# A change to a kernel

A Trainium2 kernel in raw Bass. Each change is traced through the code before it is run; then its result is given, and at the end why.

## The inputs

From the reference program:

~~~python
D_MODEL = 1024
BATCH = 1
SEQ = 256
DEPTH = 2
DEC_BATCH = 8
DEC_SEQ = 1
PAST_LEN = 1024
PAGE_SIZE = 128
N_EVEN = (DEPTH + 1) // 2
N_ODD = DEPTH // 2
MIX_WIDTH = D_MODEL
CONV_CH = MIX_WIDTH // 2
CONV_GROUPS = 8
CONV_W = 3
SGU_CH = MIX_WIDTH // 2
SGU_GROUPS = 4
SGU_GROUP_CH = SGU_CH // SGU_GROUPS
CHUNK = 128
N_HEADS = 16
HEAD_DIM = MIX_WIDTH // N_HEADS
N_KV_HEADS = 4
GROUP = N_HEADS // N_KV_HEADS
ROPE_DIM = HEAD_DIM // 4
ROPE_THETA = 500000.0
IDX_HEADS = 8
IDX_DIM = 64
IDX_ROPE_DIM = IDX_DIM // 4
TOPK_MAX = 256
Q_BLOCK = 64
D_FF = 256 * ((8 * D_MODEL // 3 + 255) // 256)
N_EXPERTS = 8
TOP_K = 2
D_EXPERT = D_MODEL
ALPHA = (2 * DEPTH) ** 0.25
BETA = (8 * DEPTH) ** -0.25
LN_EPS = 1e-5
EVEN_IN = 3 * CONV_CH + 2 * SGU_CH
EVEN_SPLITS = [CONV_CH, 2 * CONV_CH, 3 * CONV_CH, 3 * CONV_CH + SGU_CH]
Q_END = N_HEADS * HEAD_DIM
K_END = Q_END + N_KV_HEADS * HEAD_DIM
V_END = K_END + N_KV_HEADS * HEAD_DIM
QI_END = V_END + IDX_HEADS * IDX_DIM
~~~

The reference program's inputs, by name, type and shape:

~~~text
x_prompt: float32 [1, 256, 1024]
x_sample: float32 [8, 1, 1024]
cache_k: float32 [1, 80, 128, 4, 64]
cache_v: float32 [1, 80, 128, 4, 64]
cache_kidx: float32 [1, 80, 128, 64]
state_conv: float32 [1, 8, 2, 512]
page_table: int32 [8, 8]
ln1_g: float32 [2, 1024]
ln1_b: float32 [2, 1024]
ln2_g: float32 [2, 1024]
ln2_b: float32 [2, 1024]
w_in_even: float32 [1, 1024, 2560]
conv_w: float32 [1, 3, 512]
sgu_ln_g: float32 [1, 512]
sgu_ln_b: float32 [1, 512]
sgu_w: float32 [1, 4, 128, 128]
sgu_b: float32 [1, 4, 128]
w_out_even: float32 [1, 1024, 1024]
ffn_w1: float32 [1, 1024, 2816]
ffn_w3: float32 [1, 1024, 2816]
ffn_w2: float32 [1, 2816, 1024]
w_in_odd: float32 [1, 1024, 2120]
w_out_odd: float32 [1, 1024, 1024]
router_w: float32 [1, 1024, 8]
router_b: float32 [1, 8]
moe_w1: float32 [1, 8, 1024, 1024]
moe_w3: float32 [1, 8, 1024, 1024]
moe_w2: float32 [1, 8, 1024, 1024]
~~~

## The kernel

This version passes the check below. Parts that the changes do not touch are left out, as marked.

~~~python
from contextlib import ExitStack
import numpy as np
import concourse.bass as bass
from concourse import mybir
F32 = mybir.dt.float32
I32 = mybir.dt.int32
U32 = mybir.dt.uint32
ALU = mybir.AluOpType
ACT = mybir.ActivationFunctionType
AX = mybir.AxisListType.X
P = 128
D = 1024
KD = D // P
TP, TS = 256, 8
T = TP + TS
CH = 512
FF = 2816
KF = FF // P
NE = 8
CAP = 96
NT = CAP // 32
ROUNDS = -(-(TP + TS) // CAP)
MAXP = NE + 2 * (TP + TS) // CAP
PAST, PAGE = 1024, 128
NPOOL = 80
NPG = PAST // PAGE
RUN = 8
TOPK_P, TOPK_S = 64, 256
ALPHA = 4.0 ** 0.25
EPS = 1e-5
NEG = -1e30
TAKEN = -3e38
NSLOT = 6
NB = 4
V_LN1G, V_LN1B, V_LN2G, V_LN2B, V_SG, V_SB, V_CW, NVEC = 0, 16, 32, 48, 64, 68, 72, 84
QI, KI, KK, VV, QQ = 0, 4, 5, 7, 9
ROPED = [QI, QI + 1, QI + 2, QI + 3, KI, KK, KK + 1] + [QQ + c for c in range(KD)]
class Count:
    def __init__(self, sem):
        self.sem, self.base, self.k, self.phase = sem, 0, 0, 0
    def inc(self, ins, by=1):
        ins.then_inc(self.sem, by)
        self.k += by
        return self.base + self.k
    def enter(self, i, per):
        self.start, self.per = self.base + self.k, per
        self.base, self.k, self.phase = self.start + i * per, 0, self.start
    def leave(self, n):
        assert self.k == self.per, (self.k, self.per)
        self.base, self.k = 0, self.start + n * self.per
        self.phase = 0
def build(nc, x_prompt, x_sample, cache_k, cache_v, cache_kidx, state_conv, page_table,
# ... lines 53 to 57 left out
    with ctx:
        ctx.enter_context(nc.allow_non_contiguous_dma(reason="small tables and packed vectors"))
        def sb(name, shape, dt=F32):
            return ctx.enter_context(nc.sbuf_tensor(name, shape, dt))
        def sem(name):
            return ctx.enter_context(nc.semaphore(name))
        slot = [sb(f"slot{i}", [P, 4096]) for i in range(NSLOT)]
        xw = sb("xw", [P, KD, T + 2])
        rw = sb("rw", [P, KD, T + 2])
        xT, rT = xw[:, :, 0:T], rw[:, :, 0:T]
        sqT = sb("sqT", [P, KD, T])
        hT = sb("hT", [P, KF, T])
        yT = sb("yT", [P, KD, T])
        scr = sb("scr", [P, 6144])
        cache = sb("cache", [P, 2048])
        square = sb("square", [P, 5, P])
        rope = sb("rope", [P, 2, T])
        pick = sb("pick", [8, P])
# ... lines 76 to 123 left out
        mx8p = sb("mx8p", [P, 8])
        ident = square[:, 0, :]
        rot = square[:, 1, :]
        swap = square[:, 2, :]
        before = square[:, 3, :]
        all1 = square[:, 4, :]
        ps = [ctx.enter_context(nc.psum_tensor(f"ps{i}", [P, 512], F32)) for i in range(8)]
        xtok = scr[:, 0:2048].rearrange("p (t d) -> p t d", t=2)
# ... lines 132 to 146 left out
        S = [scr[:, 2048 + 1024 * i:3072 + 1024 * i].rearrange("p (u h s) -> p u h s", u=2, h=2) for i in range(2)]
        PT = [scr[:, 4096 + 1024 * i:5120 + 1024 * i] for i in range(2)]
# ... lines 149 to 151 left out
        X = cache[:, 0:1032]
# ... lines 153 to 157 left out
        SS = slot[1][:, 0:1032]
# ... lines 159 to 171 left out
        KT = [slot[s][:, :].rearrange("p (b j x) -> p b j x", b=4, j=2) for s in (3, 0)]
# ... lines 173 to 194 left out
        def slab(s, k, n):
            return slot[s][:, 0:k * n].rearrange("p (k n) -> p k n", k=k)
# ... lines 197 to 231 left out
        xt_t, xt_copied, rows_stored = sem("xt_t"), sem("xt_copied"), sem("rows_stored")
# ... lines 233 to 249 left out
        S_EIN, S_EOUT, S_UP, S_UPLAST = (0, 1, 2, 3, 4), (5, 0), (1, 2, 3, 4, 5), 0
        S_DOWN, S_OIN, S_OOUT = (1, 2, 3, 4), (5, None, 1, 2, 3), (4, 5)
        EIN_ORDER = (4, 1, 2, 3, 0)
        TURN = (4, 5, 7)
        G_EIN = KD
        MIX_ORDER = ((0, 0), (1, 0), (0, 1), (1, 1), (1, 2), (0, 2), (1, 3), (0, 3))
        G_MIX = G_EIN + 16
        G_EOUT = G_MIX + 8
        G_UP = G_EOUT + KD
        G_DOWN = G_UP + 2 * KF
        G_OIN = G_DOWN + KD
        G_OOUT = G_OIN + 18
        kdim = "(k p) n -> p k n"
        def moe_slab(s):
            if s < 4:
                return slot[s][:, :].rearrange("p (k w n) -> p k w n", k=2, w=2)
            return slab(s, 4, D)
        def up_views(s):
            v = slot[s][:, :].rearrange("p (w k n) -> p w k n", w=2, k=KD)
            return v[:, 0], v[:, 1]
        @block.sync
        def _(sp):
            last = [None] * NSLOT
            def slot_free(s, value):
                if last[s] is not None:
                    sp.wait_ge(group_done, last[s])
                last[s] = value
            def load(s, dst, src):
                sp.dma_start(dst, src).then_inc(slab_in[s], 16)
            sp.dma_start(xtok, x_prompt[0].rearrange("(t p) d -> p t d", p=P)).then_inc(x_in, 16)
            sp.dma_start(xstok, x_sample[:, 0, :]).then_inc(x_in, 16)
            sp.dma_start(square[:], c_square.rearrange("a p q -> p a q")).then_inc(consts_in, 16)
            w = w_in_even[0].rearrange(kdim, p=P)
            for n, (s, c) in enumerate(zip(S_EIN, EIN_ORDER)):
# ... lines 284 to 336 left out
            def load_expert(s, e):
                if s < 4:
                    for w, src in enumerate((moe_w1[0], moe_w3[0])):
                        rows = src[bass.ds(e, 1), 256 * s:256 * s + 256, :]
                        load(s, moe_slab(s)[:, :, w, :], rows.rearrange("e (k p) n -> p (e k) n", p=P))
                else:
                    rows = moe_w2[0][bass.ds(e, 1), CH * (s - 4):CH * (s - 4) + CH, :]
                    load(s, moe_slab(s), rows.rearrange("e (k p) n -> p (e k) n", p=P))
# ... lines 345 to 385 left out
        def _(pool):
            pool.memset(ones[:], 1.0 / D).then_inc(pool_consts, 1)
            pool.memset(one8[:], 1.0).then_inc(pool_consts, 1)
            pool.iota(iota8[:], pattern=[[1, 8]], base=0, channel_multiplier=0,
                      allow_small_or_imprecise_dtypes=True).then_inc(pool_consts, 1)
            pool.iota(iotac[:], pattern=[[1, CAP]], base=1, channel_multiplier=0,
                      allow_small_or_imprecise_dtypes=True).then_inc(pool_consts, 1)
            pool.iota(rowb[:], pattern=[[CAP, NE]], base=-1, channel_multiplier=0,
                      allow_small_or_imprecise_dtypes=True).then_inc(pool_consts, 1)
            pool.memset(eps[:], EPS).then_inc(pool_consts, 1)
            n = 0
# ... lines 397 to 430 left out
            def gather_k(n, j):
                pool.indirect_dma_start(out=kraw[n % 2][j], out_offset=None, in_=krows,
                                        in_offset=off(1 + n // 2, 2 * j + n % 2)).then_inc(k_in[n % 2][j], 16)
            def gather_v(b):
                pool.indirect_dma_start(out=vraw[b], out_offset=None, in_=vrows,
                                        in_offset=off(0, b)).then_inc(v_in[b % 2], 16)
            def cosine(q, group):
                if q < 4:
                    pool.wait_ge(biased, 4)
                else:
                    pool.wait_ge(group_free, G_OIN + group + 1)
                if q >= 2:
                    pool.wait_ge(roped, q - 1)
                n = ROPED[q]
                pool.tensor_tensor((mean, rstd)[q % 2][:], hT[:, n, :], rope[:, 0, :], ALU.mult).then_inc(cosd, 1)
# ... lines 446 to 512 left out
        def _(pe):
# ... lines 514 to 516 left out
            def arrived(s, by=16):
                loads[s].k += by
                pe.wait_ge(slab_in[s], loads[s].base + loads[s].k)
            def bank():
                g = done.base + done.k
                if done.phase + done.k >= NB:
                    pe.wait_ge(group_free, g - (NB - 1))
                return ps[(done.phase + done.k) % NB]
            def group(lhs, rhs, n, m=P, ready=None, mid=None):
                out = bank()[0:m, 0:T]
                for k in range(n):
                    if mid and k == n // 2:
                        mid()
                    if ready:
                        pe.wait_ge(*ready(k))
                    mm = pe.matmul(out, lhs(k), rhs(k), start=(k == 0), stop=(k == n - 1))
                done.inc(mm)
            def stats(c, n, src, sq, ready):
                if c == 0 and got[0]:
                    pe.wait_ge(var_done, got[0])
                pe.wait_ge(*ready)
                squares[0] += 1
                pe.wait_ge(sq_done, squares[0])
                pe.matmul(ps[4][:, 0:T], ones[:], src[:, c, :], start=(c == 0), stop=(c == n - 1))
                mm = pe.matmul(ps[5][:, 0:T], ones[:], sq[:, c, :], start=(c == 0), stop=(c == n - 1))
                if c == n - 1:
                    mm.then_inc(stats_done, 1)
                    got[0] += 1
            squares = [0]
            def strips(c, src, ready):
                if c == 1:
                    pe.wait_ge(var_done, got[0])
                pe.wait_ge(*ready)
                squares[0] += 2
                pe.wait_ge(sq_done, squares[0])
                for a, (v, k) in enumerate(((src, c - 1), (sqT, c - 1), (src, c), (sqT, c))):
                    mm = pe.matmul(ps[4][32 * a:32 * a + 32, 0:T], ones[:, 0:32], v[:, k, :],
                                   start=(c == 1), stop=(c == KD - 1))
                if c == KD - 1:
                    mm.then_inc(strips_done, 1)
            def totals():
                got[0] += 1
                pe.wait_ge(strip_ready, 1)
                pe.wait_ge(part_done, got[0] - 1)
                pe.matmul(ps[4][:, 0:T], strip[:, 0:1].to_broadcast([P, P]), var[:], start=True, stop=True)
                pe.matmul(ps[5][:, 0:T], strip[:, 1:2].to_broadcast([P, P]), var[:], start=True,
                          stop=True).then_inc(stats_done, 1)
            def opening(blocks, raw, scaled, g0, scaled0):
                for i, lhs in enumerate(blocks):
                    out = bank()[:, 0:T + 2]
                    for k in range(KD):
                        if i == 0:
                            if k == KD - 2:
                                strips(KD - 1, raw, (group_free, g0 + KD))
                            pe.wait_ge(rg_done, scaled0 + k + 1)
                        if i == 1 and k == 1:
                            totals()
                        mm = pe.matmul(out, lhs(k), scaled[:, k, :], start=(k == 0), stop=(k == KD - 1))
                    done.inc(mm)
            def turn_rows(c):
                pe.wait_ge(group_free, G_OOUT + c + 1)
                if c >= 3:
                    pe.wait_ge(xt_copied, c - 2)
                for t in range(3):
                    m = P if t < 2 else 8
                    mm = pe.transpose(ps[TURN[c % 3]][0:m, P * t:P * t + P], rT[:, c, P * t:P * t + m], ident)
                mm.then_inc(xt_t, 1)
            def router(h):
                for a in range(4):
                    mm = pe.matmul(ps[6][32 * a:32 * a + 32, 0:T], wrx[:, 4 * h + a, :], rT[:, 4 * h + a, :],
                                   start=(h == 0), stop=(h == 1))
                return mm
# ... lines 589 to 592 left out
            for c in range(KD):
                b = bank()
                for t in range(2):
                    pe.transpose(b[:, P * t:P * t + P], xtok[:, t, P * c:P * c + P], ident)
                done.inc(pe.transpose(b[:, TP:T], xstok[:, P * c:P * c + P], square[0:8, 0, 0:8]))
            pe.wait_ge(group_free, KD)
            for n, s in enumerate(S_EIN[0:4]):
# ... lines 600 to 602 left out
                if n == 1:
                    pe.wait_ge(even_in, 16 * 12)
                    pe.wait_ge(causal_w, 1)
                    pe.wait_ge(pool_consts, 6)
                    pe.transpose(ps[6][:, 0:NVEC], vecraw, square[0:NVEC, 0, 0:NVEC])
                    for c in range(4):
                        mm = pe.transpose(ps[6][:, 128 + 16 * c:144 + 16 * c], str_[:, P * c:P * c + P], square[0:16, 0, 0:16])
                    mm.then_inc(even_t, 1)
                    for g in range(4):
                        mm = pe.transpose(ps[7][:, P * g:P * g + P], wsr[:, g, :], ident)
                    mm.then_inc(even_t, 1)
                    for c in range(4):
                        stats(c, 4, hT[:, 16:20, :], sqT, (group_free, G_EIN + c + 1))
                if n == 3:
                    pe.wait_ge(x_ready, 4)
                    pe.wait_ge(even_tc, 2)
                    for t in range(2):
                        for c in range(4):
                            mm = pe.transpose(ps[6 + t][:, P * c:P * c + P], hT[:, 16 + c, P * t:P * t + P], ident)
                    mm.then_inc(vt_done, 1)
            s = S_EIN[4]
            arrived(s)
            for n, (mix, j) in enumerate(MIX_ORDER):
                if not mix:
                    group(lambda k: slab(s, KD, 512)[:, k, P * j:P * j + P], x, KD)
                else:
                    pe.wait_ge(vt_copied, 1)
                    b = bank()
                    for t in range(2):
                        mm = pe.matmul(b[:, P * t:P * t + P], vtok[:, t, P * j:P * j + P], wsT[:, j, :],
                                       start=True, stop=True)
                    done.inc(mm)
            def tails():
                pe.wait_ge(z_done, 1)
                for c in range(4):
                    mm = pe.transpose(ps[6][0:10, P * c:P * c + P], zlast[:, c, :], ident)
                mm.then_inc(z_t, 1)
                for c in range(4):
                    mm = pe.transpose(ps[7][0:8, P * c:P * c + P], hT[:, 16 + c, TP:T], ident)
                mm.then_inc(z_t, 1)
            mixed = [4 * mix + j for mix, j in MIX_ORDER]
            for n, sl in enumerate(S_EOUT):
                arrived(sl)
                for j in range(4):
# ... lines 647 to 652 left out
                    if c in (2, 4, 6):
                        strips(c - 1, rT, (group_free, G_EOUT + c))
            def up(s, by=32, first=False):
                arrived(s, by)
                for j in range(2):
                    for a, v in enumerate(up_views(s)):
                        ready = (lambda k: (x_ready, 4 + k + 1)) if first and j == 0 and a == 0 else None
                        group(lambda k: v[:, k, P * j:P * j + P], lambda k: rT[:, k, :], KD, ready=ready)
            arrived(S_UP[0], 32)
            a, b = up_views(S_UP[0])
            opening([lambda k, v=v, j=j: v[:, k, P * j:P * j + P] for j in range(2) for v in (a, b)],
                    rT, xw, G_EOUT, 0)
            for n, sl in enumerate(S_UP[1:] + S_UP + (S_UPLAST,)):
                up(sl, first=(n == 0))
            pe.wait_ge(wr_ready, 1)
            pe.matmul(ps[7][:, 0:8], all1, wsum[:, 0, :], start=True, stop=True)
            pe.matmul(ps[7][:, 8:16], all1, wsum[:, 1, :], start=True, stop=False)
            pe.matmul(ps[7][:, 8:16], one8[0:1, :], wrb[:], start=False, stop=True).then_inc(wr_t, 1)
            for i in range(2):
                for pair in range(2):
# ... lines 673 to 675 left out
                    for j in range(2):
# ... lines 677 to 688 left out
                        for a in range(4):
                            mm = pe.transpose(ps[6 + c % 2][:, P * a:P * a + P], kiraw[:, c, P * a:P * a + P], ident)
                        mm.then_inc(ki_t, 1)
            pe.wait_ge(idx_in, 16 * 15)
            turned = []
            def rotate(n, g):
                q = len(turned)
                if q < 4:
                    pe.wait_ge(biased, q + 1)
                else:
                    pe.wait_ge(group_free, G_OIN + g + 1)
                if q:
                    pe.wait_ge(roped, q)
                pe.matmul(ps[4][:, 0:T], rot, hT[:, n, :], start=True, stop=True).then_inc(rot_done, 1)
                turned.append(n)
            def oin(w, j, m=P, ready=None, mid=None):
                group(lambda k: w[:, k, P * j:P * j + m], x, KD, m=m, ready=ready, mid=mid)
            def tally(s):
                pe.wait_ge(ge_done, s + 1)
                pe.wait_ge(mask_in, 48)
                out = ps[7 if s < 4 else 3][:, 288 + s:289 + s]
                pe.matmul(out, bdiag, sst[:, 1:2], start=True, stop=True).then_inc(tally_done, 1)
            def dots(u):
                t, c0 = u // 2, 2 * (u % 2)
                L = P * (t + 1)
                for half in range(2):
                    if u:
                        pe.wait_ge(rel_done, 2 * (u - 1) + half + 1)
                    for c in range(2):
                        mm = pe.matmul(ps[5 + half][:, 256 * c:256 * c + L],
                                       hT[64 * half:64 * half + 64, QI + c0 + c, P * t:P * t + P],
                                       hT[64 * half:64 * half + 64, KI, 0:L], start=True, stop=True)
                    mm.then_inc(dots_done, 1)
            wqi, wkk, wq = slab(5, KD, 512), slab(1, KD, 512), [slab(2, KD, 512), slab(3, KD, 512)]
# ... lines 723 to 734 left out
            for t in range(2):
                pe.transpose(ps[7][:, 192 + 8 * t:200 + 8 * t], wiT[:, P * t:P * t + P], square[0:8, 0, 0:8])
            pe.wait_ge(wrow_done, 1)
            pe.matmul(ps[7][:, 64:192], pick[:], wrow, start=True, stop=True)
            pe.wait_ge(roped, 4)
            pe.matmul(ps[7][:, 0:32].rearrange("p (c b) -> p c b", c=4), swap, hT[:, QI:QI + 4, TP:T],
                      start=True, stop=True).then_inc(prep_done, 1)
            oin(wkk, 2, mid=lambda: rotate(KK, 6))
            pe.wait_ge(roped, 5)
# ... lines 744 to 746 left out
            def sample_dots():
# ... lines 748 to 751 left out
                for half in range(2):
                    for j in range(4):
                        pe.matmul(ps[5 + half][32 * j:32 * j + 32, :], qiB[:, 4 * half + j, :], kiT[:, 4 * half + j, :],
                                  start=True, stop=True)
                for half in range(2):
                    for j in range(4):
                        mm = pe.matmul(ps[7][32 * j:32 * j + 32, 256 + 8 * half:264 + 8 * half],
                                       qiB[0:64, 4 * half + j, :], hT[0:64, KI, TP:T], start=True, stop=True)
                mm.then_inc(sdots_done, 1)
            def sample_scores():
                pe.wait_ge(srel_done, 3)
                for e in range(2):
                    for half in range(2):
                        pe.matmul(ps[5 + e][:, :], wm[:, 2 * half + e, :], relB[:, 512 * half:512 * half + 512],
                                  start=(half == 0), stop=(half == 1))
                for half in range(2):
                    mm = pe.matmul(ps[7][:, 272:280], wm[:, 2 * half, :], relB[:, 1024 + 8 * half:1032 + 8 * half],
                                   start=(half == 0), stop=(half == 1))
                mm.then_inc(sscore_done, 1)
            for i in range(KD):
# ... lines 772 to 776 left out
                if i < 2:
                    dots(2 + i)
                if i == 2:
                    sample_dots()
                if i == 3:
                    sample_scores()
                if i >= 5:
                    tally(i - 5)
                if i == 6:
                    pe.wait_ge(roped, 7)
                    pe.wait_ge(group_free, G_OIN + 10)
                    pe.wait_ge(x_copied, 3)
                    for t in range(2):
                        for c in range(4):
                            mm = pe.transpose(ps[5 + t][:, P * c:P * c + P], hT[:, KK + c, P * t:P * t + P], ident)
                    mm.then_inc(tok_t, 1)
                if i == 7:
                    pe.wait_ge(tok_copied, 2)
                    for c in range(4):
                        pe.transpose(ps[5][0:8, P * c:P * c + P], hT[:, KK + c, TP:T], ident)
                    for t in range(2):
                        pe.transpose(ps[6][:, 64 * t:64 * t + 64], hT[0:64, KI, P * t:P * t + P], square[0:64, 0, 0:64])
                    pe.transpose(ps[6][0:8, 128:192], hT[0:64, KI, TP:T], square[0:64, 0, 0:64]).then_inc(tok_t, 1)
            rotate(QQ + 7, 17)
            tally(3)
            assert turned == ROPED, turned
            def k_unit(n, jj, j):
                i = 8 * n + 4 * jj + j
                if jj == 0:
                    pe.wait_ge(k_in[n % 2][j], 16 * (n // 2 + 1))
                if i >= 2:
                    pe.wait_ge(k_copied, i - 1)
                for r in range(4):
                    mm = pe.transpose(ps[i % 2][:, P * r:P * r + P],
                                      kraw[n % 2][j][:, 256 * r + P * jj:256 * r + P * jj + P], ident)
                mm.then_inc(k_t, 1)
            def k_logits(n, jj):
                hf, par = n // 2, n % 2
                pe.wait_ge(k_copied, 8 * n + 4 * jj + 4)
                for j in range(4):
                    mm = pe.matmul(ps[2 + hf][32 * j:32 * j + 32, :],
                                   qw[:, jj, 2 * j + par, 16 - 16 * par:48 - 16 * par], KT[par][:, j, jj, :],
                                   start=(par == 0 and jj == 0), stop=(par == 1 and jj == 1))
                mm.then_inc(k_mm, 1)
            def logits(u):
                t, c0 = u // 4, 2 * (u % 4)
                L = P * (t + 1)
                for half in range(2):
                    if u in (5, 7):
                        out = ps[half]
                        if u == 7:
                            pe.wait_ge(lg_read, 2 * 5 + half + 1)
                    else:
                        out = ps[4 + half]
                        if u:
                            pe.wait_ge(lg_read, 2 * (u - 1 if u < 5 else 4) + half + 1)
                    for c in range(2):
                        mm = pe.matmul(out[:, 256 * c:256 * c + L],
                                       hT[64 * half:64 * half + 64, QQ + c0 + c, P * t:P * t + P],
                                       hT[64 * half:64 * half + 64, KK + c0 // 4, 0:L], start=True, stop=True)
                    mm.then_inc(lg_done, 1)
            def probs_t(u, half):
                t = u // 4
                nb = t + 1
                v = 2 * u + half
                pe.wait_ge(exp_done, v + 1)
                if v:
                    pe.wait_ge(pt_copied, v)
                for c in range(2):
                    for k in range(nb):
                        mm = pe.transpose(ps[6][:, P * (c * nb + k):P * (c * nb + k) + P],
                                          S[u % 2][:, half, c, P * k:P * k + P], ident)
                mm.then_inc(pt_done, 1)
            def values(u, half):
                t, c0 = u // 4, 2 * (u % 4)
                nb = t + 1
                v = 2 * u + half
                pe.wait_ge(pt_copied, v + 1)
                if v == 0:
                    pe.wait_ge(key_read, 3)
                    pe.wait_ge(own_read, 1)
                if u and half == 0:
                    pe.wait_ge(o_copied, u)
                head = 2 * (c0 // 4) + half
                for c in range(2):
                    for k in range(nb):
                        mm = pe.matmul(ps[7][:, P * c + 64 * half:P * c + 64 * half + 64],
                                       PT[v % 2][:, P * (c * nb + k):P * (c * nb + k) + P],
                                       ktv[:, k, 256 + 64 * head:320 + 64 * head],
                                       start=(k == 0), stop=(k == nb - 1))
                mm.then_inc(o_done, 1)
            def heads_t(u):
                pe.wait_ge(on_done, u + 1)
                for c in range(2):
                    mm = pe.transpose(ps[7][:, 256 + P * c:256 + P * c + P], on[u % 2][:, P * c:P * c + P], ident)
                mm.then_inc(ot_done, 1)
            def sample_values(par):
                pe.wait_ge(v_in[par], 64)
                for r in range(RUN):
                    for j in range(4):
                        pe.matmul(ps[2 + par][32 * j:32 * j + 32, 0:256], PTs[:, r, 32 * j:32 * j + 32],
                                  vraw[2 * j + par][:, 256 * r:256 * r + 256], start=(r == 0), stop=False)
                pe.matmul(ps[2 + par][:, 0:256], PTs[0:8, 8, :], kvs[0:8, 256:512],
                          start=False, stop=True).then_inc(sv_done, 1)
            pe.wait_ge(group_free, G_OOUT)
            pe.wait_ge(roped, len(ROPED))
            pe.wait_ge(tok_copied, 5)
            logits(0)
            k_unit(0, 0, 0)
            k_unit(0, 0, 1)
            pe.wait_ge(key_read, 3)
            pe.wait_ge(qw_done, 1)
            for par in range(2):
                for jj in range(2):
                    for j in range(4):
                        mm = pe.matmul(ps[7][32 * j:32 * j + 32, 0:8],
                                       qw[:, jj, 2 * j + par, 16 - 16 * par:48 - 16 * par], hT[:, KK + jj, TP:T],
                                       start=(par == 0 and jj == 0), stop=(par == 1 and jj == 1))
            mm.then_inc(own_done, 1)
            for u in range(4):
                if u:
                    k_unit(u, 0, 0)
                    k_unit(u, 0, 1)
                    k_logits(u - 1, 1)
                logits(u + 1)
                if u:
                    heads_t(u - 1)
                if u == 0:
                    tally(4)
                k_unit(u, 0, 2)
                k_unit(u, 0, 3)
                probs_t(u, 0)
                if u == 0:
                    tally(5)
                k_unit(u, 1, 0)
                if u == 1:
                    tally(7)
                probs_t(u, 1)
                k_unit(u, 1, 1)
                if u == 2:
                    pe.wait_ge(key_read, 7)
                k_logits(u, 0)
                values(u, 0)
                k_unit(u, 1, 2)
                if u == 0:
                    tally(6)
                k_unit(u, 1, 3)
                values(u, 1)
            k_logits(3, 1)
            pe.wait_ge(k_copied, 32)
            logits(5)
            for u in range(4, 8):
                probs_t(u, 0)
                heads_t(u - 1)
                if u < 6:
                    logits(u + 2)
                probs_t(u, 1)
                if u == 5:
                    pe.wait_ge(sexp_done, 1)
                    for a in range(2):
                        for r in range(4):
                            mm = pe.transpose(ps[2 + a][:, P * r:P * r + P],
                                              SS[:, 512 * a + P * r:512 * a + P * r + P], ident)
                    mm.then_inc(spt_done, 1)
                if u == 6:
                    pe.wait_ge(spt_copied, 2)
                    pe.transpose(ps[2][0:8, 0:P], SS[:, 1024:1032], ident).then_inc(spt_done, 1)
                if u == 7:
                    sample_values(1)
                values(u, 0)
                values(u, 1)
                if u == 6:
                    pe.wait_ge(spt_copied, 3)
                    sample_values(0)
            for par in range(2):
                pe.wait_ge(om_done, par + 1)
            for j in range(2):
                for par in range(2):
                    mm = pe.matmul(ps[0][:, 32 * j:32 * j + 32], om[par][:, P * j:P * j + P], pickq,
                                   start=(par == 0), stop=(par == 1))
            mm.then_inc(so_t, 1)
            heads_t(7)
            pe.wait_ge(so_done, 1)
            pe.wait_ge(o_copied, 8)
            for n, sl in enumerate(S_OOUT):
                arrived(sl, 64)
                for j in range(4):
                    c = 4 * n + j
                    group(lambda k: slab(sl, KD, 512)[:, k, P * j:P * j + P], y, KD)
                    if c:
                        turn_rows(c - 1)
                    if c == 5:
                        router(0)
            turn_rows(KD - 1)
            router(1).then_inc(l_done, 1)
            pe.wait_ge(l_copied, 1)
            for t in range(3):
                m = P if t < 2 else 8
                mm = pe.matmul(ps[6][0:m, 288 + 8 * t:296 + 8 * t], lsb[:, P * t:P * t + m], comb[:], start=True, stop=True)
            mm.then_inc(route_done, 1)
            pe.wait_ge(chosen, 1)
            for t in range(4):
                m = 8 if t == 2 else P
                out = ps[6][0:m, 320 + 8 * t:328 + 8 * t]
                last = min(t, 2)
                for k in range(last + 1):
                    mk = P if k < 2 else 8
                    w = before if k == t else all1
                    mm = pe.matmul(out, w[0:mk, 0:m], choice[0:mk, 2, k, :], start=(k == 0), stop=(k == last))
            mm.then_inc(counted, 1)
            pe.wait_ge(sel_ready, 1)
            pe.wait_ge(xhat_done, 3)
            for a in range(2):
                for c in range(4):
                    for t in range(3):
                        m = P if t < 2 else 8
                        mm = pe.matmul(ps[(3, 7)[a]][:, CAP * c:CAP * c + CAP],
                                       xrow[0:m, t, P * (4 * a + c):P * (4 * a + c) + P], sel[0:m, t, :],
                                       start=(t == 0), stop=(t == 2))
                mm.then_inc(xq_t, 1)
            pe.wait_ge(passes_ready, 1)
            n = pe.value_load(npass[0:1, 0:1], min_val=NE, max_val=MAXP)
            def rows_t():
                for a in range(2):
                    for c in range(4):
                        mm = pe.transpose(ps[a][:, CAP * c:CAP * c + CAP], xg[:, P * (4 * a + c):P * (4 * a + c) + P],
                                          square[0:CAP, 0, 0:CAP])
                    mm.then_inc(xq_t, 1)
            def hidden_t(t, base):
                pe.wait_ge(h_done, base + t + 1)
                if t == 2:
                    pe.wait_ge(h_copied, base + 1)
                for half in range(2):
                    mm = pe.transpose(ps[(3, 7, 3)[t]][:, P * half:P * half + P], hmid[:, t, P * half:P * half + P], ident)
                mm.then_inc(h_t, 1)
            def down(t, m, base):
                if m % 4 == 0:
                    pe.wait_ge(h_copied, base + t + 1)
                if m == 0:
                    pe.wait_ge(o_free, base + t + 1)
                for j in range(4):
                    mm = pe.matmul(ps[4 + t][32 * j:32 * j + 32, 0:256],
                                   hTs[:, t, m % 2, 32 * (m // 2):32 * (m // 2) + 32],
                                   moe_slab(4 + m // 4)[:, m % 4, 256 * j:256 * j + 256], start=(m == 0), stop=(m == KD - 1))
                return mm
            with pe.Fori(0, n) as i:
                for s in range(NSLOT):
                    loads[s].enter(i, 32 if s < 4 else 16)
                pe.wait_ge(xq_copied, 2 * i + 2)
                for k in range(KD):
                    if k % 2 == 0:
                        arrived(k // 2, 32)
                    for t in range(NT):
                        for j in range(4):
                            mm = pe.matmul(ps[t][32 * j:32 * j + 32, :].rearrange("p (w n) -> p w n", w=2),
                                           xgT[:, k, 32 * t:32 * t + 32],
                                           moe_slab(k // 2)[:, k % 2, :, 256 * j:256 * j + 256],
                                           start=(k == 0), stop=(k == KD - 1))
                        if k == KD - 1:
                            mm.then_inc(w13_done, 1)
                    if k in (1, 3, 5):
                        mm.then_inc(k_used, 1)
                base = NT * i
                hidden_t(0, base)
                hidden_t(1, base)
                pe.wait_ge(xg_in, 16 * (i + 1))
                rows_t()
                arrived(4)
                for t in range(NT):
                    for m in range(4):
                        mm = down(t, m, base)
                    if t == 0:
                        hidden_t(2, base)
                mm.then_inc(m_used, 1)
                arrived(5)
                for t in range(NT):
                    for m in range(4, KD):
                        mm = down(t, m, base)
                    mm.then_inc(w2_done, 1)
                for s in range(NSLOT):
                    loads[s].leave(n)
        @block.scalar
        def _(act):
            norms, cen = [0], [0]
            def squares(n, src, ready):
                for c in range(n):
                    act.wait_ge(ready[0], ready[1] + c + 1)
                    act.activation(sqT[:, c, :], src[:, c, :], ACT.Square).then_inc(sq_done, 1)
            def ki_copy(b):
                act.wait_ge(ki_t, b + 1)
                act.copy(kiT[:, b], ps[6 + b % 2][:, :]).then_inc(ki_copied, 1)
            def open_norm(raw, scaled, g0, g, b, beside=None):
                act.mul(scaled[:, :, T], vec[:, g:g + KD], -1.0)
                act.copy(scaled[:, :, T + 1], vec[:, b:b + KD])
                for c in range(KD):
                    act.wait_ge(group_free, g0 + c + 1)
                    act.activation(sqT[:, c, :], raw[:, c, :], ACT.Square).then_inc(sq_done, 1)
                    act.activation(scaled[:, c, 0:T], raw[:, c, :], ACT.Identity,
                                   scale=vec[:, g + c:g + c + 1]).then_inc(rg_done, 1)
                    if beside:
                        beside(c)
            def norm(n, dst, src, g, b, between=None):
                norms[0] += 1
                act.wait_ge(var_done, norms[0])
                act.activation(rstd[:], var[:], ACT.Sqrt, bias=eps[:, 0:1]).then_inc(std_done, 1)
                for c in range(n):
                    cen[0] += 1
                    act.wait_ge(centred, cen[0])
                    act.activation(dst[:, c, :], src[:, c, :], ACT.Identity, scale=vec[:, g + c:g + c + 1],
                                   bias=vec[:, b + c:b + c + 1]).then_inc(x_ready, 1)
                    if between:
                        between(c)
            def silus(m):
                if m < 2:
                    act.wait_ge(fold_done, 2 * m + 1)
                    act.activation(silu[:, m, :], silu[:, m, :], ACT.Silu,
                                   bias=fc[:, 4 * m + 1:4 * m + 2]).then_inc(silu_done, 1)
                    return
                act.wait_ge(group_done, G_UP + 2 * m + 1)
                if m < 4:
                    act.wait_ge(hid_done, m - 1)
                else:
                    act.wait_ge(group_free, G_UP + 2 * m - 2)
                act.activation(silu[:, m % 2, :], ps[(G_UP + 2 * m) % NB][:, 0:T], ACT.Silu).then_inc(silu_done, 1)
            vT = hT[:, 16:20, :]
            squares(4, vT, (group_free, G_EIN))
            act.wait_ge(even_tc, 2)
            act.wait_ge(pool_consts, 6)
            norm(4, vT, vT, V_SG, V_SB)
            act.wait_ge(zeros_ready, 1)
            act.dma_start(r_rows.rearrange("(p a) (c q) -> p (a c) q", p=96, q=512),
                          silu[0:96].rearrange("p a t -> p (a t)")[:, 0:512].unsqueeze(1)
                          .to_broadcast([96, 2 * (MAXP + 2), 512])
                          ).then_inc(rows_cleared, 16)
            open_norm(rT, xw, G_EOUT, V_LN1G, V_LN1B)
            norm(KD, rT, rT, V_LN1G, V_LN1B, between=lambda c: silus(c // 4) if c in (3, 7) else None)
            for m in range(2, KF):
                silus(m)
            open_norm(xT, rw, G_DOWN, V_LN2G, V_LN2B, beside=ki_copy)
            def bias_qi(i):
                act.wait_ge(fold_done, 4 + i + 1)
                act.activation(hT[:, QI + i, :], hT[:, QI + i, :], ACT.Identity,
                               bias=fc[:, 2 * i + 1:2 * i + 2]).then_inc(biased, 1)
            norm(KD, xT, xT, V_LN2G, V_LN2B)
            for i in range(4):
                bias_qi(i)
            def evac(i, dst):
                act.wait_ge(group_done, G_OIN + i + 1)
                act.copy(dst, ps[(G_OIN + i) % NB][:, 0:T]).then_inc(group_free, 1)
            def relus(u):
                L = P * (u // 2 + 1)
                for half in range(2):
                    v = 2 * u + half
                    act.wait_ge(dots_done, v + 1)
                    if v >= 2:
                        act.wait_ge(rel_used, v - 1)
                    src = ps[5 + half][:, :].rearrange("p (c s) -> p c s", c=2)[:, :, 0:L]
                    act.activation(rel[half][:, :, 0:L], src, ACT.Relu, scale=0.125).then_inc(rel_done, 1)
            act.wait_ge(group_free, G_OIN + 4)
            evac(4, hT[:, KI, :])
            act.wait_ge(group_done, G_OIN + 6)
            act.mul(wiT, ps[(G_OIN + 5) % NB][0:8, 0:T], 8.0 ** -0.5).then_inc(group_free, 1)
            act.wait_ge(mask_in, 48)
            act.mul(sc[:, 0, 0:P], tri[:, P:2 * P], NEG).then_inc(sc_clear, 1)
            act.mul(sc[:, 1, :], tri, NEG).then_inc(sc_clear, 1)
            evac(6, hT[:, KK, :])
            evac(7, hT[:, KK + 1, :])
            evac(8, hT[:, KK + 2, :])
            relus(0)
            evac(9, hT[:, KK + 3, :])
            relus(1)
            for i in range(KD):
                act.wait_ge(group_done, G_OIN + 10 + i + 1)
                act.mul(hT[:, QQ + i, :], ps[(G_OIN + 10 + i) % NB][:, 0:T], 0.125).then_inc(group_free, 1)
                if i < 2:
                    relus(2 + i)
                if i == 2:
                    act.wait_ge(sdots_done, 1)
                    for half in range(2):
                        act.activation(relB[:, 512 * half:512 * half + 512], ps[5 + half][:, :], ACT.Relu,
                                       scale=0.125).then_inc(srel_done, 1)
                    act.activation(relB[:, 1024:1040], ps[7][:, 256:272], ACT.Relu, scale=0.125).then_inc(srel_done, 1)
                if i == 3:
                    act.wait_ge(sscore_done, 1)
                    for e in range(2):
                        act.copy(X[:, 0:1024].rearrange("q (c e p) -> q e c p", c=4, e=2)[:, e],
                                 ps[5 + e][:, :].rearrange("q (c p) -> q c p", c=4)).then_inc(x_copied, 1)
                    act.copy(X[:, 1024:1032], ps[7][:, 272:280]).then_inc(x_copied, 1)
                if i == 6:
                    act.wait_ge(tok_t, 1)
                    for t in range(2):
                        act.copy(ktv[:, t, :], ps[5 + t][:, :]).then_inc(tok_copied, 1)
                if i == 7:
                    act.wait_ge(tok_t, 2)
                    act.copy(kvs[:], ps[5][0:8, :]).then_inc(tok_copied, 1)
                    act.copy(kit[:, 0:2, :], ps[6][:, 0:128].rearrange("p (t d) -> p t d", t=2)).then_inc(tok_copied, 1)
                    act.copy(kit[0:8, 2, :], ps[6][0:8, 128:192]).then_inc(tok_copied, 1)
            def k_copy(n, jj, j):
                i = 8 * n + 4 * jj + j
                act.wait_ge(k_t, i + 1)
                if n >= 2:
                    act.wait_ge(k_mm, 2 * (n - 2) + jj + 1)
                act.copy(KT[n % 2][:, j, jj, :], ps[i % 2][:, :]).then_inc(k_copied, 1)
            def exps(u, half):
                L = P * (u // 4 + 1)
                act.wait_ge(lg_read, 2 * u + half + 1)
                for c in range(2):
                    col = 4 * (u % 4) + 2 * c + half
                    row_ = S[u % 2][:, half, c, 0:L]
                    ins = act.activation(row_, row_, ACT.Exp, bias=stat[:, col:col + 1],
                                         accum_out=stat[:, 16 + col:17 + col])
                ins.then_inc(exp_done, 1)
            def probs_by_key(u, half):
                n = 256 * (u // 4 + 1)
                v = 2 * u + half
                act.wait_ge(pt_done, v + 1)
                if v >= 2:
                    act.wait_ge(o_done, v - 1)
                act.copy(PT[v % 2][:, 0:n], ps[6][:, 0:n]).then_inc(pt_copied, 1)
            def heads_out(u):
                t, c0 = u // 4, 2 * (u % 4)
                act.wait_ge(ot_done, u + 1)
                act.copy(yT[:, c0:c0 + 2, P * t:P * t + P],
                         ps[7][:, 256:512].rearrange("p (c q) -> p c q", c=2)).then_inc(o_copied, 1)
# ... lines 1201 to 1266 left out
                def gate_up(t):
                    act.wait_ge(w13_done, base + t + 1)
                    if t == 2:
                        act.wait_ge(h_done, base + 1)
                    act.activation(silug[:, t % 2, :], ps[t][:, 0:256], ACT.Silu).then_inc(gated, 1)
                def hidden_by_channel(t):
                    act.wait_ge(h_t, base + t + 1)
                    act.copy(hTs[:, t].rearrange("p h q -> p (h q)"), ps[(3, 7, 3)[t]][:, 0:256]).then_inc(h_copied, 1)
# ... lines 1275 to 1285 left out
        def _(dve):
            V = nc.vector
# ... lines 1288 to 1290 left out
            def mark(ins):
                return chain.inc(ins)
            def link(ins):
                dve.wait_ge(dchain, chain.inc(ins))
            def filled(ahead=0):
                dve.wait_ge(group_done, free.base + free.k + 1 + ahead)
                return ps[(free.phase + free.k + ahead) % NB]
            def residual(n, out, x):
                for c in range(n):
                    free.inc(V.scalar_tensor_tensor(out=out[:, c, :], in0=x[:, c, :], scalar=ALPHA,
                                                    in1=filled()[:, 0:T], op0=ALU.mult, op1=ALU.add))
            folds, parts = [0], [0]
            def fold_a(i, dst):
                b = filled()
                link(V.tensor_copy(fc[:, 2 * i:2 * i + 2], b[:, T:T + 2]))
                free.inc(V.scalar_tensor_tensor(out=dst, in0=mean[:], scalar=fc[:, 2 * i:2 * i + 1],
                                                in1=b[:, 0:T], op0=ALU.mult, op1=ALU.add))
            def fold_b(dst):
                dve.wait_ge(group_free, free.k)
                V.tensor_tensor(dst, dst, rstd[:], ALU.mult).then_inc(fold_done, 1)
                folds[0] += 1
            def fold(i, dst):
                fold_a(i, dst)
                fold_b(dst)
# ... lines 1315 to 1428 left out
            V.tensor_copy(vrow, ps[7][0:8, :]).then_inc(z_copied, 1)
            residual(KD, rT, xT)
            dve.wait_ge(rows_cleared, 16)
            def open_hidden(m):
                dve.wait_ge(silu_done, m + 1)
                dve.wait_ge(fold_done, folds[0])
                V.scalar_tensor_tensor(out=hT[:, m, :], in0=hT[:, m, :], scalar=fc[:, 4 * m + 3:4 * m + 4],
                                       in1=silu[:, m, :], op0=ALU.add, op1=ALU.mult).then_inc(hid_done, 1)
            def up_step(c):
                if c == 3:
                    fold(1, hT[:, 0, :])
                if c == 5:
                    fold(2, silu[:, 1, :])
                if c == 6:
                    open_hidden(0)
                if c == 7:
                    fold(3, hT[:, 1, :])
                    open_hidden(1)
            open_norm(rT, silu[:, 0, :], up_step)
            def hidden(m, dst):
                filled(1)
                b = ps[(free.phase + free.k + 1) % NB]
                free.inc(V.tensor_tensor(dst, silu[:, m % 2, :], b[:, 0:T], ALU.mult), 2)
# ... lines 1452 to 1462 left out
            V.tensor_copy(wbc[:].rearrange("p a e -> p (a e)"), ps[7][:, 0:16]).then_inc(wr_copied, 1)
            residual(KD, xT, rT)
            after = {3: 1, 5: 2, 7: 3}
            open_norm(xT, hT[:, QI, :], lambda c: fold(after[c], hT[:, QI + after[c], :]) if c in after else None)
# ... lines 1467 to 1469 left out
            def turn():
                q = ropes[0]
                n = ROPED[q]
                dve.wait_ge(rot_done, q + 1)
                link(V.tensor_tensor(var[:], ps[4][:, 0:T], rope[:, 1, :], ALU.mult))
                dve.wait_ge(cosd, q + 1)
                V.tensor_tensor(hT[:, n, :], (mean, rstd)[q % 2][:], var[:], ALU.add).then_inc(roped, 1)
                ropes[0] += 1
# ... lines 1478 to 1498 left out
            def weigh(u):
                t, c0 = u // 2, 2 * (u % 2)
                L = P * (t + 1)
# ... lines 1502 to 1514 left out
            def select(t, rounds):
                L = P * (t + 1)
                dst = work[:, t, 0:L]
                for i in rounds:
                    src = dst if i else sc[:, t, 0:L]
                    link(V.max(out=mx8p[:], in_=src))
                    link(V.match_replace(out=dst, in_to_replace=mx8p[:], in_values=src, imm_value=TAKEN))
                if i == TOPK_P // 8 - 1:
                    link(V.scalar_tensor_tensor(out=dst, in0=dst, scalar=TAKEN / 2, in1=tri[:, 256 - L:256],
                                                op0=ALU.is_gt, op1=ALU.max))
            kx, ki, kt = key[:, 0:1], key[:, 1:2], key[:, 2:3]
            junk = SS
            def radix(s):
                thr = kt.bitcast(F32) if s else thr0
                link(V.tensor_scalar(relB[:, 0:1032] if s < 4 else SS, X, thr, 0.0, ALU.is_ge, ALU.add, accum_out=sst[:, 0:1]))
                V.tensor_scalar(sst[:, 1:2], sst[:, 0:1], lim, None, ALU.is_ge).then_inc(ge_done, 1)
# ... lines 1531 to 1572 left out
            def masked_logits(u):
                t = u // 4
                L = P * (t + 1)
                if u >= 2:
                    dve.wait_ge(pt_done, 2 * (u - 1))
                for half in range(2):
# ... lines 1579 to 1586 left out
                    V.tensor_reduce(out=stat[:, col:col + 3:2], in_=dst, axis=AX, op=ALU.max,
                                    negate=True).then_inc(lg_read, 1)
            def heads(u):
                dve.wait_ge(o_done, 2 * (u + 1))
                col = 4 * (u % 4)
                link(V.reciprocal(stat[:, 32 + col:36 + col], stat[:, 16 + col:20 + col]))
                V.tensor_tensor(on[u % 2].rearrange("p (h d) -> p h d", h=4),
                                ps[7][:, 0:256].rearrange("p (h d) -> p h d", h=4),
                                stat[:, 32 + col:36 + col].unsqueeze(2).to_broadcast([P, 4, 64]),
                                ALU.mult).then_inc(on_done, 1)
# ... lines 1597 to 1641 left out
            link(V.scalar_tensor_tensor(out=SS[:, 1024:1032], in0=X[:, 1024:1032], scalar=NEG,
                                        in1=own, op0=ALU.mult, op1=ALU.add))
            V.tensor_reduce(out=sst[:, 2:3], in_=SS, axis=AX, op=ALU.max, negate=True).then_inc(smax_done, 1)
            for u in range(4, 8):
                if u < 6:
# ... lines 1647 to 1661 left out
            def part(c):
                dve.wait_ge(xt_copied, c + 1)
                for t in range(3):
                    m = P if t < 2 else 8
                    ins = V.bn_stats(bnp[0:m, t, 6 * c:6 * c + 6], xrow[0:m, t, P * c:P * c + P])
                ins.then_inc(part_read, 1)
            link(V.memset(var[:, 0:6], 1.0))
            for c in range(KD):
                free.inc(V.scalar_tensor_tensor(out=rT[:, c, :], in0=xT[:, c, :], scalar=ALPHA,
                                                in1=filled()[:, 0:T], op0=ALU.mult, op1=ALU.add))
                if c > 1:
# ... lines 1673 to 1745 left out
            def rows_by_channel(banks, base):
                for a in range(2):
                    dve.wait_ge(xq_t, base + a + 1)
                    for c in range(4 * a, 4 * a + 4):
                        ins = V.tensor_scalar(xgT[:, c, :], ps[banks[a]][:, CAP * (c % 4):CAP * (c % 4) + CAP],
                                              vec[:, V_LN1G + 8 + c:V_LN1G + 9 + c], vec[:, V_LN1B + 8 + c:V_LN1B + 9 + c],
                                              ALU.mult, ALU.add)
                    ins.then_inc(xq_copied, 1)
# ... lines 1754 to 1797 left out
            def scale(t):
                m = P if t < 2 else 8
                a = res[0:m, t, 0, :]
                dve.wait_ge(fstd, t + 1)
                then(V.reciprocal(fin[0:m, t, 15:16], fin[0:m, t, 14:15]))
                V.scalar_tensor_tensor(out=a, in0=a, scalar=fin[0:m, t, 15:16], in1=cache[0:m, D:2 * D],
                                       op0=ALU.mult, op1=ALU.add).then_inc(final_ready, 1)
# ... lines 1805 to 1807 left out
def constants():
    square = np.zeros((5, P, P), np.float32)
    square[0] = np.eye(P)
    for h in (0, 64):
        for i in range(8):
            square[1, h + i + 8, h + i] = -1.0
            square[1, h + i, h + i + 8] = 1.0
    square[2] = np.roll(np.eye(P), 64, axis=0)
    square[3] = np.triu(np.ones((P, P)), 1)
    square[4] = 1.0
    inv = np.float32(500000.0) ** (-np.arange(8, dtype=np.float32) / np.float32(8))
    pos = np.concatenate([np.arange(TP), np.full(TS, PAST)]).astype(np.float32)
# ... lines 1820 to 1850 left out
    digit = np.stack([(row % 16).astype(np.uint32) << np.uint32(28 - 4 * s) for s in range(8)], 1).view(np.int32)
    return {"c_square": square, "c_rope": rope, "c_pick": pick, "c_mask": mask, "c_tail": tail,
            "c_digit": np.ascontiguousarray(digit),
            "c_comb": (row[:, None] % 32 == np.arange(NE)[None, :]).astype(np.float32)}
INPUTS = ["x_prompt", "x_sample", "cache_k", "cache_v", "cache_kidx", "state_conv", "page_table",
# ... lines 1856 to 1858 left out
OUTPUTS = [(1, TP, D), (TS, 1, D), (1, 1, TP, 4, 64), (1, 1, TP, 4, 64), (1, 1, TP, 64), (1, 1, 2, CH),
           (1, TS, 1, 4, 64), (1, TS, 1, 4, 64), (1, TS, 1, 64), (1, TS, 2, CH), (1, TS, 1, CH)]
def kernel(**inputs):
# ... lines 1862 to 1866 left out
    args = [nc.dram_tensor(name, a.shape, mybir.dt.from_np(a.dtype), kind="ExternalInput").ap()
            for name, a in arrays.items()]
    scratch = [nc.dram_tensor(name, shape, F32, kind="Internal").ap()
               for name, shape in (("r_rows", ((MAXP + 2) * CAP, D)),)]
    args += scratch
    args += [nc.dram_tensor(f"out_{i}", shape, F32, kind="ExternalOutput").ap() for i, shape in enumerate(OUTPUTS)]
# ... lines 1873 to 1876 left out
~~~

## The check

Each version is built for the chip and then run in the instruction-level simulator with its race detector on. The run must end, and the outputs must be finite and agree with the reference within bounds. A version can fail by a data race, a semaphore race, a deadlock, NaN or inf, wrong values, a read of memory that it has not written, or a refusal by the build. The simulator fills memory that was never written with NaN and refuses most reads of bytes that still belong to an earlier tile.

## Change 1, to the kernel above

~~~diff
--- before.py
+++ after.py
@@ -974,6 +974,10 @@
                 m = P if t < 2 else 8
                 mm = pe.matmul(ps[6][0:m, 288 + 8 * t:296 + 8 * t], lsb[:, P * t:P * t + m], comb[:], start=True, stop=True)
             mm.then_inc(route_done, 1)
+            def keep_busy(n):
+                for _ in range(n):
+                    pe.matmul(ps[2][:, 0:2 * P], ident, square[:, 1:3, :].rearrange("p a q -> p (a q)"), start=True, stop=True)
+            keep_busy(9)
             pe.wait_ge(chosen, 1)
             for t in range(4):
                 m = 8 if t == 2 else P
@@ -984,6 +988,7 @@
                     w = before if k == t else all1
                     mm = pe.matmul(out, w[0:mk, 0:m], choice[0:mk, 2, k, :], start=(k == 0), stop=(k == last))
             mm.then_inc(counted, 1)
+            keep_busy(2)
             pe.wait_ge(sel_ready, 1)
             pe.wait_ge(xhat_done, 3)
             for a in range(2):
~~~

### Trace

1. Inventory.
- Hunk 1: defines `keep_busy(n)` in the PE stream and calls `keep_busy(9)` between the matmul that increments `route_done` and `pe.wait_ge(chosen, 1)`. Each trip is one matmul into `ps[2][:, 0:256]` with stationary `ident` and moving `square[:, 1:3, :]` flattened to [128, 256]. It carries no semaphore.
- Hunk 2: `keep_busy(2)` between the matmul that increments `counted` and `pe.wait_ge(sel_ready, 1)`. It touches the same buffers.

2. Operand legality. `ident` is `square[:, 0, :]`, [128, 128] fp32. Slices 1 and 2 of `square` are 128 columns each and adjacent, so `"p a q -> p (a q)"` merges to step 1, count 256. The output is 256 fp32, 1 KiB, inside one 2 KiB bank. The stationary and moving operands both span 128 partitions. `n` is a parameter, so the outer `n = pe.value_load(...)` is not disturbed. All operands are legal.

3. Who writes the operands? `sp.dma_start(square[:], ...)` fills all five slices at once. By this point PE has read `ident` in many transposes, `rot` in `rotate` and `swap` in the matmul into `ps[7][:, 0:32]`. The wait on `consts_in` lies in left-out lines, but those printed users come earlier on the same queue. No printed line writes `square` afterwards, and `before` and `all1` of the same tensor are still read in the `counted` group. The aliases defined in the left-out lines cannot be checked.

4. Could bank 2 still hold a live group? Group numbers: G_EIN 8, G_MIX 24, G_EOUT 32, G_UP 40, G_DOWN 84, G_OIN 92, G_OOUT 110. With NB = 4, the eight output groups 110 to 117 use banks 2, 3, 0, 1, 2, 3, 0, 1. The last use of bank 2 is group 114, c = 4. Its reader is the DVE `free.inc(V.scalar_tensor_tensor(out=rT[:, c, :] ...` at c = 4, which brings `group_free` to 115. Before the first `keep_busy`, PE runs `turn_rows(KD - 1)`, whose `pe.wait_ge(group_free, G_OOUT + c + 1)` with c = 7 waits for 118. The increments sit on the reading instructions, so the reads of groups 110 to 117 have finished. Bank 2 has been drained.

5. Could an older attention reader still be in bank 2? `sample_values(0)` writes `ps[2]`, and its results lead to `om`. PE waits `om_done` for 1 and 2 before the `so_t` matmuls, well before group 110. The copies of transposed scores out of `ps[2]` are covered by `pe.wait_ge(spt_copied, 3)` before `sample_values(0)`. The bodies of those readers are left out, but these waits already guard group 110's write to the same bank in the order shown.

6. Does another engine enter bank 2 during the added matmuls? In the window, the printed PE outputs for other engines are `ps[6]` (router, route, counts), and `ps[4]`, `ps[5]`, `ps[7]` from `turn_rows`. The next `xq_t` group uses `ps[3]` and `ps[7]`. The next printed reader of `ps[2]` is `gate_up(2)` on ScalarE, behind `act.wait_ge(w13_done, base + t + 1)`. That increment comes from PE matmuls issued after the added ones. The Trainium skill's PSUM page states that matmuls start and complete in program order, so the added writes finish before that increment.

7. Does leftover data or a status bit corrupt the expert loop? In the first trip, `ps[2]` is written for t = 2 at k = 0 with `start=True`, which overwrites all 512 columns of each 32-row quadrant; k = 1 to 7 accumulate. The added `start=True` writes clear bits of bank 2 only. The open sums at each call are none: the `counted` group in `ps[6]` ends with `stop=True` at t = 3 before `keep_busy(2)`, and the route matmuls are each complete. The eleven added matmuls overwrite one another on one in-order engine, with no reader between.

8. Do counts shift? `route_done` and `counted` stay attached to the earlier `mm`, since `keep_busy` does not assign to it. `done.k`, `loads` and `got` are untouched, so `bank()` is unaffected. PE still meets `chosen` and `sel_ready` after a finite delay, with nothing added for which the producers wait. Neither a hang nor a changed wait results.

9. Finite values? `square[1]` holds 0, 1 and -1, `square[2]` a rolled identity; the products are finite and never read.

10. Weighing. The riskiest new access is the first write to `ps[2]` after group 114's evacuation, closed by the wait for 118 in `turn_rows(KD - 1)`. The later hand-over to `gate_up(2)` closes through `w13_done`. The residue is an unseen alias of `square` or an unseen user of bank 2. The forecast is a pass.

Verdict before the run: it passes the check (chance of passing: 94 in 100).

### Result

The version passed the check. It also gave the right result on a Trainium2 chip.

## Why change 1 passed

A near version failed with a data race:

~~~text
PsumBankConflict: PSUM bank conflict (core 0): PE WRITE(ps5) and the earlier Activation READ(ps5) both use PSUM bank 5, partitions 0-31, and nothing orders them: the earlier instruction is Activation instruction #243 and engine PE is only synchronized with Activation instructions through #241.
Prior Instruction I-3538 : ACT TensorCopy out=[dt.float32@hT_set+2944:[[5808, 8], [1, 128]]] in=[dt.float32@ps5_set+256:[[512, 8], [1, 128]]]  update:S[xt_copied]++1
[cut]
~~~

From that version to this one:

~~~diff
--- before.py
+++ after.py
@@ -977,5 +977,5 @@
             def keep_busy(n):
                 for _ in range(n):
-                    pe.matmul(ps[5][:, 0:T], ident, rT[:, 0, :], start=True, stop=True)
+                    pe.matmul(ps[2][:, 0:2 * P], ident, square[:, 1:3, :].rearrange("p a q -> p (a q)"), start=True, stop=True)
             keep_busy(9)
             pe.wait_ge(chosen, 1)
~~~

The place most easily broken is the PSUM bank that `keep_busy` writes. The added matmuls carry no wait of their own, so earlier waits on the PE queue must already cover the bank's last reader.

Bank 2 last held output group 114 (groups 110 and 114 use it, as `NB` is 4). Its reader, the DVE `free.inc(V.scalar_tensor_tensor(out=rT[:, c, :]` at c = 4, raises `group_free` to 115. `turn_rows(KD - 1)` waits `pe.wait_ge(group_free, G_OOUT + c + 1)`, that is 118, before the first added matmul. The next printed reader, `gate_up(2)`, waits on `w13_done` from later PE matmuls; the Trainium skill's PSUM page says matmuls complete in program order.

The near version wrote `ps[5]`. `TURN[7 % 3]` is bank 5, so `turn_rows(KD - 1)` had just filled it, and ScalarE copies it out under `xt_copied`. For c = 7, PE waits for only five such copies. The message names a ScalarE read of `ps5` at #243, while PE is synchronized only through #241. That it is the c = 7 copy is likely. The message supplies the rule: a PE write and another engine's read of one bank in the same 32-partition quadrant (here bank 5, partitions 0-31) need an order. The changed line moves the write to a bank already drained, and the operand to `square`. The run on a Trainium2 chip was also right.

The trace in hindsight. The forecast was right. Step 4 decided it: groups 110 to 117 take banks 2, 3, 0, 1 twice, group 114 is bank 2's last, and the wait for 118 covers its read at 115. Step 6 closed the hand-over to `gate_up(2)`. Step 6 listed `ps[5]` among the `turn_rows` banks. Steps 3 and 5 rested partly on left-out lines, the aliases of `square` and the readers of `ps[2]`; the pass settles both doubts for the simulated run, and the right chip result agrees.

To carry over. When filler matmuls without waits are added, take the bank they write and find the last reader on another engine and the earlier wait on the same PE queue that covers it; a bank turned over just before, as bank 5 here, may still be being read.
